# A change to a kernel

A Trainium2 kernel in raw Bass. Each change is traced through the code before it is run; then its result is given, and at the end why.

## The inputs

From the reference program:

~~~python
D_MODEL = 1024
BATCH = 1
SEQ = 1024
DEPTH = 1
CHUNK = 64
HEAD_DIM = 64
A_Q_HEADS = 8
A_KV_HEADS = 2
A_GROUP = A_Q_HEADS // A_KV_HEADS
A_WINDOW = 128
A_BAND = A_WINDOW // CHUNK
B_HEADS = 8
B_LEFT_CHUNKS = 8
B_BAND = B_LEFT_CHUNKS + 1
B_REL_CLIP = 256
T5_BUCKETS = 32
T5_MAX_DIST = 128
D_FF = 4 * D_MODEL
EPS = 1e-6
SCALE = HEAD_DIM ** -0.5
NEG = -1e30
A_Q_W = A_Q_HEADS * HEAD_DIM
A_KV_W = A_KV_HEADS * HEAD_DIM
B_W = B_HEADS * HEAD_DIM
MIX_W = A_Q_W + B_W
IN_W = A_Q_W + 2 * A_KV_W + 3 * B_W
kernel_name = "hybrid_swa_sink_chunked_relbias_block"
_drawn_inputs = setup_inputs
def setup_inputs(seed: int = 0) -> dict:
    key = jax.random.key(seed)
    ks = jax.random.split(key, 14)
    f32 = jnp.float32
    nrm = lambda k, shp, sc: jax.random.normal(k, shp, f32) * sc
    return {
        "x": nrm(ks[0], (BATCH, SEQ, D_MODEL), 1.0),
        "w_in": nrm(ks[1], (DEPTH, D_MODEL, IN_W), D_MODEL ** -0.5),
        "b_in": nrm(ks[2], (DEPTH, IN_W), 0.02),
        "w_out": nrm(ks[3], (DEPTH, MIX_W, D_MODEL), MIX_W ** -0.5),
        "sinks": nrm(ks[4], (DEPTH, A_Q_HEADS), 0.5),
        "t5_bias": nrm(ks[5], (T5_BUCKETS, A_Q_HEADS), 0.2),
        "rel_table": nrm(ks[6], (DEPTH, 2 * B_REL_CLIP + 1, B_HEADS), 0.2),
        "g_pre_mix": 1.0 + nrm(ks[7], (DEPTH, D_MODEL), 0.05),
        "g_post_mix": 1.0 + nrm(ks[8], (DEPTH, D_MODEL), 0.05),
        "g_pre_mlp": 1.0 + nrm(ks[9], (DEPTH, D_MODEL), 0.05),
        "g_post_mlp": 1.0 + nrm(ks[10], (DEPTH, D_MODEL), 0.05),
        "w_up": nrm(ks[11], (DEPTH, D_MODEL, D_FF), D_MODEL ** -0.5),
        "w_down": nrm(ks[12], (DEPTH, D_FF, D_MODEL), D_FF ** -0.5),
    }
def setup_inputs(seed=0):
    import zlib
    import numpy as np
    out = dict(_drawn_inputs(seed))
    spreads = {}
    factors = {'sinks': 8.0}
    for name, (base, spread) in spreads.items():
        noise = np.random.default_rng([zlib.crc32(name.encode()), seed]).standard_normal(out[name].shape)
        drawn = base * np.exp(spread * noise) if base else spread * noise
        out[name] = __import__('jax').numpy.asarray(drawn.astype(out[name].dtype))
    for name, factor in factors.items():
        out[name] = (out[name] * factor).astype(out[name].dtype)
    return out
~~~

## The kernel

This version passes the check below. Parts that the changes do not touch are left out, as marked.

~~~python
import math
from contextlib import ExitStack
import numpy as np
import concourse.bass as bass
from concourse import mybir
P = 128
D = 1024
SEQ = 1024
T = SEQ // P
KT = D // P
HD = 64
FF = 4 * D
CHUNK = 64
EPS = 1e-6
SCALE = HD ** -0.5
NEG = -1e30
NPROJ = 18
AK, AV, BV, BQ, BK = 4, 5, 6, 10, 14
FC = 256
NCH = FF // FC
A_KEYS, B_KEYS = 2, 5
LA, LB = 384, 768
UNITS = 2 * T
F32 = mybir.dt.float32
F32R = mybir.dt.float32r
ALU = mybir.AluOpType
ACT = mybir.ActivationFunctionType
def t5_runs():
    rel = np.arange(LA) - 255
    n = np.abs(rel)
    large = 8 + (np.log(np.maximum(n, 1).astype(np.float32) / np.float32(8)) / np.float32(math.log(16))
                 * np.float32(8)).astype(np.int32)
    b = np.where(rel > 0, 16, 0) + np.where(n < 8, n, np.minimum(large, 15))
    cuts = [0] + [j for j in range(1, LA) if b[j] != b[j - 1]] + [LA]
    return [(cuts[r], cuts[r + 1], int(b[cuts[r]])) for r in range(len(cuts) - 1)]
def build(nc, x, w_in, b_in, w_out, sinks, t5, rel, g_pre_mix, g_post_mix, g_pre_mlp, g_post_mlp,
          w_up, w_down, out):
    ctx = ExitStack()
    base = -(-nc.sbuf_base // 64) * 64
    def sb(name, kb, shape, dt=F32):
        return nc.alloc_sbuf_tensor_at(name, shape, dt, offset=base + int(kb * 1024))
    def sem(name):
        return ctx.enter_context(nc.semaphore(name))
    with ctx:
# ... lines 45 to 50 left out
        h1_lo = sb("h1_lo", 128, [P, KT, SEQ], F32R)
        relrow = sb("relrow", 172, [8, 520])
        brow = sb("brow", 175, [8, LB])
        t5row = sb("t5row", 178, [8, 32])
        arow = sb("arow", 179, [8, LA])
        wo_hi = sb("wo_hi", 0, [P, KT, D], F32R)
        wo_lo = sb("wo_lo", 32, [P, KT, D], F32R)
        qst = sb("qst", 96, [P, 2, 2, SEQ])
        vst = sb("vst", 112, [P, 2, T, P])
        bias = sb("bias", 120, [P, 2, 2, B_KEYS * P])
        prob_a = sb("prob_a", 130, [P, 4, A_KEYS * P])
        prob_b = sb("prob_b", 130, [P, 3, B_KEYS * P])
        probT = sb("probT", 137.5, [P, 4, B_KEYS * P])
        v_tok = sb("v_tok", 147.5, [P, 5, T, P])
        mix = sb("mix", 168, [P, KT, SEQ])
        wo_raw = sb("wo_raw", 200, [P, D])
        h2_hi = sb("h2_hi", 64, [P, KT, SEQ], F32R)
        h2_lo = sb("h2_lo", 96, [P, KT, SEQ], F32R)
        xr = sb("xr", 128, [P, 2, D])
        hs = sb("hs", 136, [P, 2, D])
# ... lines 71 to 88 left out
        ident = sb("ident", 206.5, [P, P])
        small = sb("small", 207, [P, 160])
        bcol = small[:, 0:18]
        g1 = small[:, 18:26]
        g2 = small[:, 26:34]
        sink = small[:, 34:42]
        ss1, std1, var1, ya1, rs1 = (small[:, 42 + 8 * n:50 + 8 * n] for n in range(5))
        nmax = small[:, 82:84]
        rsum = small[:, 86:88]
        esink = small[:, 88:90]
        rinv = small[:, 90:92]
        ss2, std2, var2, ya2, rs2 = (small[:, 92 + 4 * n:96 + 4 * n] for n in range(5))
        den = small[:, 112:114]
        epsc = small[:, 114:115]
        scol = small[:, 116:134]
        pairsink = small[:, 134:138]
        spare = small[:, 138:141]
        ps = ctx.enter_context(nc.psum_tensor("ps", [P, 8, 512], F32))
        def two(b):
            return ps[:, b:b + 2, :].rearrange("p b n -> p (b n)")
        def score_bank(n, group_a):
            return ps[:, n % 4, :] if group_a else two(2 * (n % 2))
        def prob_of(n, group_a):
            return prob_a[:, n % 4] if group_a else prob_b[:, n % 3]
        def blocks(ap):
            return ap.rearrange("p (k n) -> p k n", n=P)
        bdram = nc.dram_tensor("bias_rows", (8, LA + LB), F32).ap()
        a_rep = nc.dram_tensor("bias_a_rep", (8, P, LA), F32).ap()
        b_rep = nc.dram_tensor("bias_b_rep", (8, P, LB), F32).ap()
        x1_dram = nc.dram_tensor("x1_rows", (SEQ, D), F32).ap()
# ... lines 119 to 145 left out
        s_vd = sem("v_stored_by_dve")
        s_stage = [sem(f"pair_staged{n}") for n in range(2)]
        s_zero = sem("query_zeros_ready")
        s_vst = [sem(f"pair_values_staged{n}") for n in range(2)]
        s_bl = [sem(f"bias_landed{n}") for n in range(2)]
        s_bm = sem("bias_masked")
        s_qk = sem("scores_ready")
        s_nm = sem("negmax_ready")
        s_exp = sem("exp_ready")
        s_es = sem("sink_exp_ready")
        s_den = sem("denominator_ready")
        s_ri = sem("rowsum_inverted")
        s_p = sem("probs_ready")
        s_pt = sem("probs_transposed")
        s_pta = sem("probsT_by_act")
        s_ptd = sem("probsT_by_dve")
        s_pv = sem("pv_done")
        s_mix = sem("mix_stored")
        s_wo = sem("wo_landed")
        s_wohi = sem("wo_hi_ready")
# ... lines 166 to 203 left out
        def rstd(dve, chain, done, ss, std, var, ya, rs):
            nc.vector.tensor_scalar(var, ss, 1.0 / D, EPS, ALU.mult, ALU.add).then_inc(chain, 1)
            nc.vector.reciprocal(ya, std).then_inc(chain, 1)
            dve.wait_ge(chain, done + 2)
            nc.vector.tensor_tensor(rs, ya, ya, ALU.mult).then_inc(chain, 1)
            dve.wait_ge(chain, done + 3)
            nc.vector.tensor_tensor(rs, rs, var, ALU.mult).then_inc(chain, 1)
            dve.wait_ge(chain, done + 4)
            nc.vector.tensor_scalar(rs, rs, -0.5, 1.5, ALU.mult, ALU.add).then_inc(chain, 1)
            dve.wait_ge(chain, done + 5)
            nc.vector.tensor_tensor(rs, rs, ya, ALU.mult).then_inc(chain, 1)
        STEP = 6
        block = ctx.enter_context(nc.Block())
        @block.sync
        def _(sp):
            def load_x(g):
                for t in (2 * g, 2 * g + 1):
                    sp.dma_start(x_all[:, t], x[t * P:(t + 1) * P, :]).then_inc(s_x[t], 16)
# ... lines 222 to 246 left out
            def stage_scores(p):
                s = p % 2
                for hh in range(2):
                    rows = 64 * (p // 2) if p < 4 else 64 * hh
                    sp.dma_start(qst[rows:rows + 64, s, hh],
                                 qkv[64 * hh:64 * hh + 64, p if p < 4 else BQ + p - 4]).then_inc(s_stage[s], 16)
                for hh in range(2):
                    h = 2 * (p % 4) + hh
                    rep, length, keys = (a_rep, LA, A_KEYS * P) if p < 4 else (b_rep, LB, B_KEYS * P)
                    sp.dma_start(bias[:, s, hh, 0:keys],
                                 bass.AP(rep.tensor, h * P * length + P - 1, [[length - 1, P], [1, keys]])
                                 ).then_inc(s_bl[s], 16)
            def stage_values(p):
                s, kv = p % 2, p // 2
                if p < 4:
                    for hh in range(2):
                        sp.dma_start(vst[:, s, :, 64 * hh:64 * hh + 64],
                                     v_tok[:, 0, :, 64 * kv:64 * kv + 64]).then_inc(s_vst[s], 16)
                else:
                    sp.dma_start(vst[:, s], v_tok[:, 1 + p - 4]).then_inc(s_vst[s], 16)
            sp.wait_ge(s_rep, 32)
# ... lines 268 to 276 left out
            for p in range(8):
                if p >= 4:
                    for n in range(2 * (p - 4) + 1, 2 * (p - 4) + 3):
                        sp.wait_ge(s_wolo, n)
                        if n < KT:
                            sp.dma_start(wo_raw[:], w_out[n * P:n * P + P, :]).then_inc(s_wo, 16)
                        else:
                            sp.dma_start(up_raw[:], w_up[0]).then_inc(s_up, 16)
                            sp.dma_start(gy[:], bass.AP(g_post_mix.tensor, 0, [[0, P], [1, D]])).then_inc(s_gy, 16)
# ... lines 286 to 303 left out
            def load_up(c):
                sp.wait_ge(s_uphi, c)
                sp.wait_ge(s_uplo, c)
                sp.dma_start(up_raw[:], w_up[bass.ds(c, 1)].rearrange("a p k n -> (a p) k n")).then_inc(s_up, 16)
            def load_dn(c):
                sp.wait_ge(s_dnhi, c)
                sp.wait_ge(s_dnlo, c)
                sp.dma_start(dn_raw[:], w_down[bass.ds(c, 1)].rearrange("a p k n -> (a p) k n")
                             ).then_inc(s_dn, 16)
# ... lines 313 to 332 left out
            sp.wait_ge(s_out, 16 * T)
        @block.gpsimd
        def _(pool):
            nc.gpsimd.memset(ident[:], 0.0).then_inc(s_id, 1)
            pool.wait_ge(s_id, 1)
            nc.gpsimd.affine_select(out=ident[:], in_=ident[:], compare_op=ALU.not_equal, fill=1.0, base=0,
                                    pattern=[[-1, P]], channel_multiplier=1).then_inc(s_id, 1)
            pool.wait_ge(s_tab, 32)
            for lo, hi, b in t5_runs():
                last = nc.gpsimd.tensor_scalar(arow[:, lo:hi], t5row[:, b:b + 1].to_broadcast([8, hi - lo]),
                                               -1.0, None, ALU.mult)
            last.then_inc(s_rows, 1)
            nc.gpsimd.tensor_scalar(brow[:, 0:384], relrow[:, 0:1].to_broadcast([8, 384]), -1.0, None,
                                    ALU.mult)
            nc.gpsimd.tensor_scalar(brow[:, 384:LB], relrow[:, 1:385], -1.0, None, ALU.mult
                                    ).then_inc(s_rows, 1)
            pool.wait_ge(s_proj, NPROJ)
            for p in range(8):
                s = p % 2
                if p >= 2:
                    pool.wait_ge(s_pv, UNITS * (p - 1))
                if p < 4:
                    rows = 64 - 64 * (p // 2)
                    nc.gpsimd.memset(qst[rows:rows + 64, s], 0.0).then_inc(s_zero, 1)
                else:
                    nc.gpsimd.memset(qst[64:128, s, 0], 0.0).then_inc(s_zero, 1)
                pool.wait_ge(s_bl[s], 32 * (p // 2 + 1))
                if p < 4:
                    nc.gpsimd.memset(bias[0:64, s, :, 0:64], -NEG)
                    nc.gpsimd.memset(bias[0:64, s, :, 192:256], -NEG)
                    nc.gpsimd.memset(bias[64:128, s, :, 0:128], -NEG).then_inc(s_bm, 1)
                else:
                    nc.gpsimd.memset(bias[0:64, s, :, 576:640], -NEG)
                    nc.gpsimd.memset(bias[64:128, s, :, 0:64], -NEG).then_inc(s_bm, 1)
            for t in range(T):
                s = t % 2
                pool.wait_ge(s_of, t + 1)
                pool.wait_ge(s_xf[s], 16 * (t // 2 + 1))
                nc.gpsimd.tensor_tensor(y[:, t], y[:, t], xf[:, s], ALU.add).then_inc(s_o, 1)
        @block.scalar
        def _(act):
            act.wait_ge(s_ch1, 1)
            nc.scalar.activation(spare[:, 2:3], epsc, ACT.Sqrt).then_inc(s_warm, 1)
            def sums_of_squares(g):
                for t in (2 * g, 2 * g + 1):
                    act.wait_ge(s_x[t], 16)
                    if t:
                        act.wait_ge(s_ss1, t)
                    nc.scalar.activation(two(6), x_all[:, t], ACT.Square, accum_out=ss1[:, t:t + 1]
                                         ).then_inc(s_ss1, 1)
                act.wait_ge(s_ss1, 2 * g + 2)
                nc.scalar.activation(std1[:, 2 * g:2 * g + 2], ss1[:, 2 * g:2 * g + 2], ACT.Sqrt, bias=epsc,
                                     scale=1.0 / D).then_inc(s_std1, 1)
            def h1_hi_tiles(g):
                for t in (2 * g, 2 * g + 1):
                    act.wait_ge(s_t1, t + 1)
                    nc.scalar.activation(h1_hi[:, :, t * P:(t + 1) * P], blocks(two(2 * (t % 2))), ACT.Copy
                                         ).then_inc(s_h1hi, 1)
            def win_hi_tile(s, landed):
                act.wait_ge(s_win[s], landed)
                for k in range(KT):
                    last = nc.scalar.activation(win_hi[:, s, k], win_raw[:, s, k], ACT.Copy, scale=g1[:, k:k + 1])
                last.then_inc(s_winhi, 1)
            sums_of_squares(0)
# ... lines 397 to 407 left out
            with act.Fori(0, NPROJ // 2 - 1) as i:
                for s in range(2):
                    act.wait_ge(s_proj, 2 * i + s + 1)
                    nc.scalar.activation(qkv[:, 2 * i + s, :], two(4 + 2 * s), ACT.Identity,
                                         bias=bcol[:, bass.ds(2 * i + s, 1)],
                                         scale=scol[:, bass.ds(2 * i + s, 1)]).then_inc(s_pev, 1)
                    win_hi_tile(s, 16 * i + 32)
            for j in range(NPROJ - 2, NPROJ):
                act.wait_ge(s_proj, j + 1)
                nc.scalar.activation(qkv[:, j, :], two(4 + 2 * (j % 2)), ACT.Identity,
                                     bias=bcol[:, j:j + 1], scale=scol[:, j:j + 1]).then_inc(s_pev, 1)
            for v in range(5):
                act.wait_ge(s_vt, 2 * v + 1)
                nc.scalar.activation(v_tok[:, v, 0:4, :].rearrange("p t d -> p (t d)"), ps[:, 2 * (v % 2), :],
                                     ACT.Copy).then_inc(s_va, 1)
            def attention(base, group_a, first_pair):
                w = A_KEYS if group_a else B_KEYS
                def exp(n):
                    t, hh = (n % UNITS) // 2, n % 2
                    c0 = (w - min(t + 1, w)) * P
                    act.wait_ge(s_nm, base + n + 1)
                    nc.scalar.activation(prob_of(n, group_a)[:, c0:w * P], prob_of(n, group_a)[:, c0:w * P], ACT.Exp,
                                         bias=nmax[:, hh:hh + 1], scale=-1.0,
                                         accum_out=rsum[:, hh:hh + 1]).then_inc(s_exp, 1)
                    if group_a:
                        nc.scalar.activation(esink[:, hh:hh + 1], pairsink[:, 2 * (n // UNITS) + hh:
                                                                           2 * (n // UNITS) + hh + 1],
                                             ACT.Exp, bias=nmax[:, hh:hh + 1], scale=-1.0).then_inc(s_es, 1)
                def store_mix(n):
                    t, hh, pair = (n % UNITS) // 2, n % 2, n // UNITS
                    if hh == 1 and t % 4 == 3:
                        g = t // 4
                        act.wait_ge(s_pv, base + n + 1)
                        nc.scalar.activation(
                            mix[:, first_pair + pair + (0 if group_a else 4), g * 512:g * 512 + 512],
                            ps[:, 6 + g, :], ACT.Copy).then_inc(s_mix, 1)
                exp(0)
                for n in range(2 * UNITS):
                    t, hh, pair = (n % UNITS) // 2, n % 2, n // UNITS
                    nk = min(t + 1, w)
                    if n + 1 < 2 * UNITS:
                        exp(n + 1)
                    act.wait_ge(s_pt, base + n + 1)
                    half = nk // 2 * P
                    nc.scalar.activation(probT[:, n % 4, half:nk * P], ps[:, 5, 0:nk * P - half], ACT.Copy
                                         ).then_inc(s_pta, 1)
                    if n >= 3:
                        store_mix(n - 3)
                    if not group_a and hh == 0:
                        kt, q = 2 * (first_pair + pair) + t // 4, t % 4
                        cols = slice(q * 256, q * 256 + 256)
                        if q == 0:
                            act.wait_ge(s_wo, 16 * (kt + 1))
                        nc.scalar.activation(wo_hi[:, kt, cols], wo_raw[:, cols], ACT.Copy).then_inc(s_wohi, 1)
                store_mix(2 * UNITS - 1)
            with act.Fori(0, 2) as i:
                attention(2 * UNITS * i, True, 2 * i)
            with act.Fori(0, 2) as i:
                attention(4 * UNITS + 2 * UNITS * i, False, 2 * i)
            def mix_hi(t, s):
                nc.scalar.activation(mixr_hi[:, s], mix[:, :, bass.ts(t, P)], ACT.Copy).then_inc(s_mh, 1)
            def h2_hi_tile(t):
                act.wait_ge(s_t2, t + 1)
                nc.scalar.activation(h2_hi[:, :, bass.ts(t, P)], blocks(two(4)), ACT.Copy).then_inc(s_h2hi, 1)
            def out_norm(t, s, between, before_h):
                act.wait_ge(s_y, t + 1)
                nc.scalar.activation(two(6), two(2 * s), ACT.Square, accum_out=ss2[:, s:s + 1]).then_inc(s_ssq, 1)
                act.wait_ge(s_ssq, 2 * t + 1)
                nc.scalar.activation(std2[:, s:s + 1], ss2[:, s:s + 1], ACT.Sqrt, bias=epsc, scale=1.0 / D
                                     ).then_inc(s_std2, 1)
                between()
                act.wait_ge(s_x1, t + 1)
                nc.scalar.activation(two(6), xr[:, s], ACT.Square, accum_out=ss2[:, 2 + s:3 + s]).then_inc(s_ssq, 1)
                act.wait_ge(s_ssq, 2 * t + 2)
                nc.scalar.activation(std2[:, 2 + s:3 + s], ss2[:, 2 + s:3 + s], ACT.Sqrt, bias=epsc, scale=1.0 / D
                                     ).then_inc(s_std2, 1)
                before_h()
                act.wait_ge(s_ch2, STEP * (2 * t + 2))
                nc.scalar.activation(hs[:, s], xr[:, s], ACT.Copy, scale=rs2[:, 2 + s:3 + s]).then_inc(s_h, 1)
            def nothing():
                pass
            def up_hi_chunk(c, dst=up_hi):
                act.wait_ge(s_up, 16 * (c + 1))
                for k in range(KT):
                    last = nc.scalar.activation(dst[:, k], up_raw[:, k], ACT.Copy, scale=g2[:, k:k + 1])
                last.then_inc(s_uphi, 1)
            act.wait_ge(s_mix, 16)
# ... lines 495 to 502 left out
                    def other_tiles():
                        mix_hi(t + 2, s)
                        h2_hi_tile(t - 2)
                    out_norm(t, s, other_tiles, nothing)
            def last_tiles():
                h2_hi_tile(T - 4)
                act.wait_ge(s_wofree, 1)
                up_hi_chunk(0)
# ... lines 511 to 513 left out
            def dn_hi_chunk(c):
                act.wait_ge(s_dn, 16 * (c + 1))
                nc.scalar.activation(dn_hi[:], dn_raw[:], ACT.Copy).then_inc(s_dnhi, 1)
            def u_hi_banks(c, slot, banks=range(4)):
                for b in banks:
                    blk, ft = b // 2, b % 2
                    act.wait_ge(s_ub, 4 * c + b + 1)
                    nc.scalar.activation(relu[:, b % 2], ps[:, b, :], ACT.Relu).then_inc(s_relu, 1)
                    act.wait_ge(s_usq, 4 * c + b + 1)
                    nc.scalar.activation(u_hi[slot][:, ft, blk * 512:blk * 512 + 512], usq[:, b % 2], ACT.Copy
                                         ).then_inc(s_uhi, 1)
# ... lines 525 to 529 left out
            def mlp_step(c, slot, last_up):
                if not isinstance(c, int) or c > 0:
                    act.wait_ge(s_d, T * c)
                dn_hi_chunk(c)
                if slot is not None:
                    u_hi_banks(c + 1, slot)
                if not last_up:
                    act.wait_ge(s_ub, 4 * (c + 2))
                    up_hi_chunk(c + 2)
# ... lines 539 to 545 left out
            for t in range(T):
# ... lines 547 to 549 left out
                act.wait_ge(s_ssf, t + 1)
                nc.scalar.activation(std1[:, t:t + 1], ss1[:, t:t + 1], ACT.Sqrt, bias=epsc, scale=1.0 / D
                                     ).then_inc(s_stdf, 1)
        @block.vector
        def _(dve):
# ... lines 555 to 559 left out
            def win_lo_tile(s, ready):
                dve.wait_ge(s_winhi, ready)
                for k in range(KT):
                    last = nc.vector.scalar_tensor_tensor(
                        out=win_lo[:, s, k], in0=win_raw[:, s, k], scalar=g1[:, k:k + 1],
                        in1=win_hi[:, s, k].bitcast(F32), op0=ALU.mult, op1=ALU.subtract)
                last.then_inc(s_winlo, 1)
            def normalize_x(g):
                two_cols = slice(2 * g, 2 * g + 2)
                dve.wait_ge(s_std1, g + 1)
                rstd(dve, s_ch1, 1 + STEP * g, ss1[:, two_cols], std1[:, two_cols], var1[:, two_cols],
                     ya1[:, two_cols], rs1[:, two_cols])
                dve.wait_ge(s_ch1, 1 + STEP * (g + 1))
                for t in (2 * g, 2 * g + 1):
                    nc.vector.tensor_scalar(x_all[:, t], x_all[:, t], rs1[:, t:t + 1], None, ALU.mult
                                            ).then_inc(s_xn, 1)
            def h1_lo_tiles(g):
                for t in (2 * g, 2 * g + 1):
                    dve.wait_ge(s_h1hi, t + 1)
                    cols = slice(t * P, (t + 1) * P)
                    nc.vector.tensor_tensor(h1_lo[:, :, cols], blocks(two(2 * (t % 2))),
                                            h1_hi[:, :, cols].bitcast(F32), ALU.subtract).then_inc(s_h1lo, 1)
# ... lines 582 to 598 left out
            for v in range(5):
                dve.wait_ge(s_vt, 2 * v + 2)
                nc.vector.tensor_copy(v_tok[:, v, 4:8, :].rearrange("p t d -> p (t d)"), ps[:, 2 * (v % 2) + 1, :]
                                      ).then_inc(s_vd, 1)
            def attention(base, group_a, first_pair):
                w = A_KEYS if group_a else B_KEYS
                def scores(n):
                    t, hh, pair = (n % UNITS) // 2, n % 2, n // UNITS
                    c0, c1 = (w - min(t + 1, w)) * P, w * P
                    if n % UNITS == 0:
                        dve.wait_ge(s_bm, first_pair + pair + (1 if group_a else 5))
                    slots = 4 if group_a else 3
                    if n >= slots:
                        dve.wait_ge(s_pt, base + n - slots + 1)
                    dve.wait_ge(s_qk, base + n + 1)
                    nc.vector.memset(spare[:, n % 2:n % 2 + 1], 0.0)
                    nc.vector.tensor_tensor_reduce(
                        prob_of(n, group_a)[:, c0:c1], score_bank(n, group_a)[:, 0:c1 - c0], bias[:, pair, hh, c0:c1], 1.0,
                        pairsink[:, 2 * pair + hh:2 * pair + hh + 1] if group_a else 3.0e38, ALU.add, ALU.min,
                        nmax[:, hh:hh + 1]).then_inc(s_nm, 1)
                def denominator(n):
                    hh = n % 2
                    dve.wait_ge(s_exp, base + n + 1)
                    if group_a:
                        dve.wait_ge(s_es, base + n + 1)
                        nc.vector.tensor_tensor(den[:, hh:hh + 1], rsum[:, hh:hh + 1], esink[:, hh:hh + 1],
                                                ALU.add).then_inc(s_den, 1)
                    else:
                        nc.vector.reciprocal(rinv[:, hh:hh + 1], rsum[:, hh:hh + 1]).then_inc(s_ri, 1)
                def normalize(n):
                    hh = n % 2
                    c0, c1 = (w - min((n % UNITS) // 2 + 1, w)) * P, w * P
                    if group_a:
                        dve.wait_ge(s_den, base + n + 1)
                        nc.vector.reciprocal(rinv[:, hh:hh + 1], den[:, hh:hh + 1]).then_inc(s_ri, 1)
                    dve.wait_ge(s_ri, base + n + 1)
                    nc.vector.tensor_scalar(prob_of(n, group_a)[:, c0:c1], prob_of(n, group_a)[:, c0:c1], rinv[:, hh:hh + 1],
                                            None, ALU.mult).then_inc(s_p, 1)
                def copy_transposed(n):
                    nk = min((n % UNITS) // 2 + 1, w)
                    half = nk // 2 * P
                    if nk > 1:
                        dve.wait_ge(s_pt, base + n + 1)
                        nc.vector.tensor_copy(probT[:, n % 4, 0:half], ps[:, 4, 0:half]).then_inc(s_ptd, 1)
                if group_a:
                    nc.vector.tensor_copy(pairsink[:], sink[:, bass.ds(2 * first_pair, 4)]).then_inc(s_psink, 1)
                    dve.wait_ge(s_psink, base_body[0] + 1)
                    nc.vector.memset(spare[:, 2:3], 0.0)
                scores(0)
                scores(1)
                denominator(0)
                normalize(0)
                for n in range(2 * UNITS):
                    t, hh, pair = (n % UNITS) // 2, n % 2, n // UNITS
                    if n + 2 < 2 * UNITS:
                        scores(n + 2)
                    if n + 1 < 2 * UNITS:
                        denominator(n + 1)
                    copy_transposed(n)
                    if n + 1 < 2 * UNITS:
                        normalize(n + 1)
                    if not group_a and hh == 0:
                        kt, q = 2 * (first_pair + pair) + t // 4, t % 4
                        cols = slice(q * 256, q * 256 + 256)
                        dve.wait_ge(s_wohi, 4 * kt + q + 1)
                        last = nc.vector.tensor_tensor(wo_lo[:, kt, cols], wo_raw[:, cols],
                                                       wo_hi[:, kt, cols].bitcast(F32), ALU.subtract)
                        if q == 3:
# ... lines 667 to 669 left out
            with dve.Fori(0, 2) as i:
                base_body[0] = i
                attention(2 * UNITS * i, True, 2 * i)
            with dve.Fori(0, 2) as i:
                attention(4 * UNITS + 2 * UNITS * i, False, 2 * i)
            def mix_lo(t, s):
                dve.wait_ge(s_mh, t + 1)
                nc.vector.tensor_tensor(mixr_lo[:, s], mix[:, :, bass.ts(t, P)], mixr_hi[:, s].bitcast(F32),
                                        ALU.subtract).then_inc(s_ml, 1)
            def h2_lo_tile(t):
                dve.wait_ge(s_h2hi, t + 1)
                cols = bass.ts(t, P)
                nc.vector.tensor_tensor(h2_lo[:, :, cols], blocks(two(4)), h2_hi[:, :, cols].bitcast(F32),
                                        ALU.subtract).then_inc(s_h2lo, 1)
            def out_norm(t, s, landed, between, before_rstd):
# ... lines 685 to 687 left out
                dve.wait_ge(s_ch2, 2 * STEP * t + STEP)
                if not isinstance(t, int) or t >= 2:
                    dve.wait_ge(s_t2, t - 1)
                nc.vector.scalar_tensor_tensor(out=hs[:, s], in0=two(2 * s), scalar=rs2[:, one], in1=gy[:],
# ... lines 692 to 694 left out
                dve.wait_ge(s_xr[s], landed)
                nc.vector.tensor_tensor(xr[:, s], xr[:, s], hs[:, s], ALU.add).then_inc(s_x1, 1)
                before_rstd()
                dve.wait_ge(s_std2, 2 * t + 2)
                rstd(dve, s_ch2, 2 * STEP * t + STEP, ss2[:, two_], std2[:, two_], var2[:, two_], ya2[:, two_],
                     rs2[:, two_])
            def nothing():
                pass
            def up_lo_k(k, c=0, hi=up_hi, lo=up_lo):
                if k == 0:
                    dve.wait_ge(s_uphi, c + 1)
                last = nc.vector.scalar_tensor_tensor(
                    out=lo[:, k], in0=up_raw[:, k], scalar=g2[:, k:k + 1], in1=hi[:, k].bitcast(F32),
                    op0=ALU.mult, op1=ALU.subtract)
                if k == KT - 1:
                    last.then_inc(s_uplo, 1)
            def dn_lo_chunk(c):
                dve.wait_ge(s_dnhi, c + 1)
                nc.vector.tensor_tensor(dn_lo[:], dn_raw[:], dn_hi[:].bitcast(F32), ALU.subtract
                                        ).then_inc(s_dnlo, 1)
# ... lines 715 to 723 left out
            def last_tiles():
                h2_lo_tile(T - 4)
                for k in range(KT):
                    up_lo_k(k)
# ... lines 728 to 730 left out
            h2_lo_tile(T - 1)
            def u_banks(c, slot, banks=range(4), first=False):
                for b in banks:
                    blk, ft, r = b // 2, b % 2, b % 2
                    cols = slice(blk * 512, blk * 512 + 512)
                    dve.wait_ge(s_relu, 4 * c + b + 1)
                    nc.vector.tensor_tensor(usq[:, r], relu[:, r], relu[:, r], ALU.mult).then_inc(s_usq, 1)
                    dve.wait_ge(s_uhi, 4 * c + b + 1)
                    nc.vector.tensor_tensor(u_lo[slot][:, ft, cols], usq[:, r], u_hi[slot][:, ft, cols].bitcast(F32),
                                            ALU.subtract).then_inc(s_ulo, 1)
            def y_tiles(c, first, prefetch):
                for t in range(T):
                    dve.wait_ge(s_d, T * c + t + 1)
                    src = two(4 + 2 * (t % 2))
                    if first:
                        nc.vector.tensor_copy(y[:, t], src).then_inc(s_yadd, 1)
                    else:
                        nc.vector.tensor_tensor(y[:, t], src, y[:, t], ALU.add).then_inc(s_yadd, 1)
                    if prefetch and 2 <= t < 2 + KT // 2:
                        up_lo_k(2 * t - 4, c + 2)
                        up_lo_k(2 * t - 3, c + 2)
# ... lines 752 to 772 left out
            def finish(t):
                one = slice(t, t + 1)
                dve.wait_ge(s_stdf, t + 1)
                rstd(dve, s_chf, STEP * t, ss1[:, one], std1[:, one], var1[:, one], ya1[:, one], rs1[:, one])
                dve.wait_ge(s_chf, STEP * t + STEP)
                nc.vector.scalar_tensor_tensor(out=y[:, t], in0=y[:, t], scalar=rs1[:, one], in1=gf[:],
                                               op0=ALU.mult, op1=ALU.mult).then_inc(s_of, 1)
            for t in range(T):
                dve.wait_ge(s_d, T * (NCH - 1) + t + 1)
                nc.vector.tensor_tensor(y[:, t], two(4 + 2 * (t % 2)), y[:, t], ALU.add).then_inc(s_yadd, 1)
                if t >= 1:
                    finish(t - 1)
            finish(T - 1)
        @block.tensor
        def _(pe):
            def three(out, w_hi_, w_lo_, x_hi_, x_lo_, start, stop):
                pe.matmul(out, w_hi_, x_hi_, start=start, stop=False)
                pe.matmul(out, w_hi_, x_lo_, start=False, stop=False)
                return pe.matmul(out, w_lo_, x_hi_, start=False, stop=stop)
            def x_transposes(g):
                for t in (2 * g, 2 * g + 1):
                    pe.wait_ge(s_xn, t + 1)
                    if t >= 2:
                        pe.wait_ge(s_h1hi, t - 1)
                        pe.wait_ge(s_h1lo, t - 1)
                    for k in range(KT):
                        last = pe.transpose(ps[:, 2 * (t % 2) + k // 4, (k % 4) * P:(k % 4) * P + P],
                                            x_all[:, t, k * P:(k + 1) * P], ident[:])
                    last.then_inc(s_t1, 1)
            def project(s, blk, ks=range(KT)):
                cols = slice(blk * 512, blk * 512 + 512)
                for k in ks:
                    last = three(ps[:, 4 + 2 * s + blk, :], win_hi[:, s, k], win_lo[:, s, k],
                                 h1_hi[:, k, cols], h1_lo[:, k, cols], k == 0, k == KT - 1)
                return last
# ... lines 808 to 833 left out
            for v in range(5):
                for half in range(2):
                    if v >= 2:
                        pe.wait_ge((s_va, s_vd)[half], v - 1)
                    for q in range(4):
                        t = 4 * half + q
                        last = pe.transpose(ps[:, 2 * (v % 2) + half, q * P:(q + 1) * P], qkv[:, AV + v, t * P:(t + 1) * P],
                                            ident[:])
                    last.then_inc(s_vt, 1)
            pe.wait_ge(s_va, 5)
            pe.wait_ge(s_vd, 5)
            def attention(base, copies, group_a, first_pair, landed, values_landed):
                w = A_KEYS if group_a else B_KEYS
                ahead = 4 if group_a else 2
                def scores(n):
                    t, hh, pair = (n % UNITS) // 2, n % 2, n // UNITS
                    nk = min(t + 1, w)
                    if n % UNITS == 0:
                        pe.wait_ge(s_stage[pair], landed)
                        pe.wait_ge(s_zero, first_pair + pair + (1 if group_a else 5))
                    if n >= ahead:
                        pe.wait_ge(s_nm, base + n - ahead + 1)
                    first = (t + 1 - nk) * P
                    for c in range(0, nk * P, 512):
                        c1 = min(c + 512, nk * P)
                        keys = slice(first + c, first + c1)
                        last = pe.matmul(score_bank(n, group_a)[:, c:c1], qst[:, pair, hh, t * P:(t + 1) * P],
                                         qkv[:, AK, keys] if group_a else
                                         qkv[:, bass.ds(BK + first_pair + pair, 1), keys].rearrange("p a n -> p (a n)"),
                                         start=True, stop=True)
                    last.then_inc(s_qk, 1)
                def transposes(n):
                    nk = min((n % UNITS) // 2 + 1, w)
                    c0 = (w - nk) * P
                    pe.wait_ge(s_p, base + n + 1)
                    for k in range(nk):
                        bank, at = (4, k) if k < nk // 2 else (5, k - nk // 2)
                        last = pe.transpose(ps[:, bank, at * P:(at + 1) * P],
                                            prob_of(n, group_a)[:, c0 + k * P:c0 + (k + 1) * P], ident[:])
                    last.then_inc(s_pt, 1)
                def weigh(m):
                    t, pair = m % T, m // T
                    nk = min(t + 1, w)
                    if t == 0:
                        pe.wait_ge(s_vst[pair], values_landed)
                    for k in range(nk):
                        key = t + 1 - nk + k
                        for hh in range(2):
                            last = pe.matmul(ps[64 * hh:64 * hh + 64, 6 + t // 4, (t % 4) * P:(t % 4) * P + P],
                                             vst[:, pair, key, 64 * hh:64 * hh + 64],
                                             probT[:, (2 * m + hh) % 4, k * P:(k + 1) * P],
                                             start=(k == 0), stop=(k == nk - 1))
                    last.then_inc(s_pv, 2)
                def copied(n):
                    pe.wait_ge(s_pta, base + n + 1)
                    if (n % UNITS) // 2 > 0:
                        pe.wait_ge(s_ptd, copies + n - 2 * (n // UNITS + 1) + 1)
                for n in range(3):
                    scores(n)
                for m in range(UNITS):
                    if m < UNITS - 1:
                        scores(2 * m + 3)
                    if m >= 1:
                        copied(2 * m - 1)
                    transposes(2 * m)
                    if m < UNITS - 2:
                        scores(2 * m + 4)
                    copied(2 * m)
                    transposes(2 * m + 1)
                    if m >= 1:
                        weigh(m - 1)
                copied(2 * UNITS - 1)
                weigh(UNITS - 1)
            per_body = 2 * UNITS - 4
            with pe.Fori(0, 2) as i:
                attention(2 * UNITS * i, per_body * i, True, 2 * i, 32 * i + 32, 32 * i + 32)
            with pe.Fori(0, 2) as i:
                attention(4 * UNITS + 2 * UNITS * i, 2 * per_body + per_body * i, False, 2 * i,
                          64 + 32 * i + 32, 64 + 16 * i + 16)
            def out_tile(t, s, low_first=False):
                pe.wait_ge(s_mh, t + 1)
                pe.wait_ge(s_ml, t + 1)
                if low_first:
                    for blk in range(2):
                        for k in range(KT):
                            last = pe.matmul(ps[:, 2 * s + blk, :], mixr_hi[:, s, k],
                                             wo_lo[:, k, blk * 512:blk * 512 + 512], start=(k == 0), stop=False)
                    last.then_inc(s_wofree, 1)
                    for blk in range(2):
                        for k in range(KT):
                            cols = slice(blk * 512, blk * 512 + 512)
                            pe.matmul(ps[:, 2 * s + blk, :], mixr_hi[:, s, k], wo_hi[:, k, cols],
                                      start=False, stop=False)
                            last = pe.matmul(ps[:, 2 * s + blk, :], mixr_lo[:, s, k], wo_hi[:, k, cols],
                                             start=False, stop=(k == KT - 1))
                else:
                    for blk in range(2):
                        cols = slice(blk * 512, blk * 512 + 512)
                        for k in range(KT):
                            last = three(ps[:, 2 * s + blk, :], mixr_hi[:, s, k], mixr_lo[:, s, k],
                                         wo_hi[:, k, cols], wo_lo[:, k, cols], k == 0, k == KT - 1)
                last.then_inc(s_y, 1)
            def h_transposes(t, s):
                pe.wait_ge(s_h, t + 1)
                if not isinstance(t, int) or t > 0:
                    pe.wait_ge(s_h2hi, t)
                    pe.wait_ge(s_h2lo, t)
                for k in range(KT):
                    last = pe.transpose(two(4)[:, k * P:(k + 1) * P], hs[:, s, k * P:(k + 1) * P], ident[:])
                last.then_inc(s_t2, 1)
# ... lines 944 to 956 left out
            h_transposes(T - 4, 0)
            out_tile(T - 1, 1, low_first=True)
            h_transposes(T - 3, 1)
            def up_bank(c, b, hi, lo):
                blk, ft = b // 2, b % 2
                cols = slice(blk * 512, blk * 512 + 512)
                fc = slice(ft * P, ft * P + P)
                for k in range(KT):
                    last = three(ps[:, b, :], hi[:, k, fc], lo[:, k, fc],
                                 h2_hi[:, k, cols], h2_lo[:, k, cols], k == 0, k == KT - 1)
                last.then_inc(s_ub, 1)
            def up(c, hi=up_hi, lo=up_lo):
                pe.wait_ge(s_uphi, c + 1)
                pe.wait_ge(s_uplo, c + 1)
                for b in range(4):
                    pe.wait_ge(s_relu, 4 * (c - 1) + b + 1)
                    up_bank(c, b, hi, lo)
            def down(c, slot):
                pe.wait_ge(s_dnhi, c + 1)
                pe.wait_ge(s_dnlo, c + 1)
                for t in range(T):
                    if t >= 2:
                        pe.wait_ge(s_yadd, T * c + t - 1)
                    if t % (T // 2) == 0:
                        pe.wait_ge(s_uhi, 4 * c + (2 if t == 0 else 4))
                        pe.wait_ge(s_ulo, 4 * c + (2 if t == 0 else 4))
                    for blk in range(2):
                        cols = slice(blk * 512, blk * 512 + 512)
# ... lines 985 to 1012 left out
def kernel(x, w_in, b_in, w_out, sinks, t5_bias, rel_table, g_pre_mix, g_post_mix, g_pre_mlp, g_post_mlp,
# ... lines 1014 to 1019 left out
    def tiles(w, rows, cols):
        k, n = w.shape
        return w.reshape(k // rows, rows, n // cols, cols).transpose(2, 1, 0, 3)
# ... lines 1023 to 1040 left out
    for name, v in arrays.items():
        v = _np.ascontiguousarray(v)
        feed[f"in_{name}"] = v
        args[name] = nc.dram_tensor(f"in_{name}", v.shape, _mybir.dt.from_np(v.dtype), kind="ExternalInput").ap()
    out = nc.dram_tensor("out_x", (SEQ, D), _mybir.dt.from_np(_np.dtype("float32")), kind="ExternalOutput").ap()
# ... lines 1046 to 1049 left out
~~~

## The check

Each version is built for the chip and then run in the instruction-level simulator with its race detector on. The run must end, and the outputs must be finite and agree with the reference within bounds. A version can fail by a data race, a semaphore race, a deadlock, NaN or inf, wrong values, a read of memory that it has not written, or a refusal by the build. The simulator fills memory that was never written with NaN and refuses most reads of bytes that still belong to an earlier tile.

## Change 1, to the kernel above

~~~diff
--- before.py
+++ after.py
@@ -57,8 +57,10 @@
         wo_lo = sb("wo_lo", 32, [P, KT, D], F32R)
         qst = sb("qst", 96, [P, 2, 2, SEQ])
         vst = sb("vst", 112, [P, 2, T, P])
-        bias = sb("bias", 120, [P, 2, 2, B_KEYS * P])
-        prob_a = sb("prob_a", 130, [P, 4, A_KEYS * P])
+        bias_a = sb("bias_a", 123, [P, 2, 2, A_KEYS * P])
+        bias_b = sb("bias_b", 120, [P, 2, 2, B_KEYS * P])
+        score_a = sb("score_a", 127, [P, 4, A_KEYS * P + 1])
+        prob_a = sb("prob_a", 131.25, [P, 4, A_KEYS * P + 1])
         prob_b = sb("prob_b", 130, [P, 3, B_KEYS * P])
         probT = sb("probT", 137.5, [P, 4, B_KEYS * P])
         v_tok = sb("v_tok", 147.5, [P, 5, T, P])
@@ -95,10 +97,8 @@
         ss1, std1, var1, ya1, rs1 = (small[:, 42 + 8 * n:50 + 8 * n] for n in range(5))
         nmax = small[:, 82:84]
         rsum = small[:, 86:88]
-        esink = small[:, 88:90]
         rinv = small[:, 90:92]
         ss2, std2, var2, ya2, rs2 = (small[:, 92 + 4 * n:96 + 4 * n] for n in range(5))
-        den = small[:, 112:114]
         epsc = small[:, 114:115]
         scol = small[:, 116:134]
         pairsink = small[:, 134:138]
@@ -152,8 +152,6 @@
         s_qk = sem("scores_ready")
         s_nm = sem("negmax_ready")
         s_exp = sem("exp_ready")
-        s_es = sem("sink_exp_ready")
-        s_den = sem("denominator_ready")
         s_ri = sem("rowsum_inverted")
         s_p = sem("probs_ready")
         s_pt = sem("probs_transposed")
@@ -253,7 +251,7 @@
                 for hh in range(2):
                     h = 2 * (p % 4) + hh
                     rep, length, keys = (a_rep, LA, A_KEYS * P) if p < 4 else (b_rep, LB, B_KEYS * P)
-                    sp.dma_start(bias[:, s, hh, 0:keys],
+                    sp.dma_start((bias_a if p < 4 else bias_b)[:, s, hh],
                                  bass.AP(rep.tensor, h * P * length + P - 1, [[length - 1, P], [1, keys]])
                                  ).then_inc(s_bl[s], 16)
             def stage_values(p):
@@ -358,12 +356,12 @@
                     nc.gpsimd.memset(qst[64:128, s, 0], 0.0).then_inc(s_zero, 1)
                 pool.wait_ge(s_bl[s], 32 * (p // 2 + 1))
                 if p < 4:
-                    nc.gpsimd.memset(bias[0:64, s, :, 0:64], -NEG)
-                    nc.gpsimd.memset(bias[0:64, s, :, 192:256], -NEG)
-                    nc.gpsimd.memset(bias[64:128, s, :, 0:128], -NEG).then_inc(s_bm, 1)
+                    nc.gpsimd.memset(bias_a[0:64, s, :, 0:64], -NEG)
+                    nc.gpsimd.memset(bias_a[0:64, s, :, 192:256], -NEG)
+                    nc.gpsimd.memset(bias_a[64:128, s, :, 0:128], -NEG).then_inc(s_bm, 1)
                 else:
-                    nc.gpsimd.memset(bias[0:64, s, :, 576:640], -NEG)
-                    nc.gpsimd.memset(bias[64:128, s, :, 0:64], -NEG).then_inc(s_bm, 1)
+                    nc.gpsimd.memset(bias_b[0:64, s, :, 576:640], -NEG)
+                    nc.gpsimd.memset(bias_b[64:128, s, :, 0:64], -NEG).then_inc(s_bm, 1)
             for t in range(T):
                 s = t % 2
                 pool.wait_ge(s_of, t + 1)
@@ -426,13 +424,12 @@
                     t, hh = (n % UNITS) // 2, n % 2
                     c0 = (w - min(t + 1, w)) * P
                     act.wait_ge(s_nm, base + n + 1)
-                    nc.scalar.activation(prob_of(n, group_a)[:, c0:w * P], prob_of(n, group_a)[:, c0:w * P], ACT.Exp,
-                                         bias=nmax[:, hh:hh + 1], scale=-1.0,
+                    if group_a:
+                        src, dst = score_a[:, n % 4, c0:], prob_a[:, n % 4, c0:]
+                    else:
+                        src = dst = prob_b[:, n % 3, c0:]
+                    nc.scalar.activation(dst, src, ACT.Exp, bias=nmax[:, hh:hh + 1], scale=-1.0,
                                          accum_out=rsum[:, hh:hh + 1]).then_inc(s_exp, 1)
-                    if group_a:
-                        nc.scalar.activation(esink[:, hh:hh + 1], pairsink[:, 2 * (n // UNITS) + hh:
-                                                                           2 * (n // UNITS) + hh + 1],
-                                             ACT.Exp, bias=nmax[:, hh:hh + 1], scale=-1.0).then_inc(s_es, 1)
                 def store_mix(n):
                     t, hh, pair = (n % UNITS) // 2, n % 2, n // UNITS
                     if hh == 1 and t % 4 == 3:
@@ -448,9 +445,13 @@
                     if n + 1 < 2 * UNITS:
                         exp(n + 1)
                     act.wait_ge(s_pt, base + n + 1)
-                    half = nk // 2 * P
-                    nc.scalar.activation(probT[:, n % 4, half:nk * P], ps[:, 5, 0:nk * P - half], ACT.Copy
-                                         ).then_inc(s_pta, 1)
+                    if group_a:
+                        nc.scalar.activation(probT[:, n % 4, 0:nk * P], ps[:, 4 + n % 2, 0:nk * P], ACT.Copy
+                                             ).then_inc(s_pta, 1)
+                    else:
+                        half = nk // 2 * P
+                        nc.scalar.activation(probT[:, n % 4, half:nk * P], ps[:, 5, 0:nk * P - half], ACT.Copy
+                                             ).then_inc(s_pta, 1)
                     if n >= 3:
                         store_mix(n - 3)
                     if not group_a and hh == 0:
@@ -607,30 +608,24 @@
                     c0, c1 = (w - min(t + 1, w)) * P, w * P
                     if n % UNITS == 0:
                         dve.wait_ge(s_bm, first_pair + pair + (1 if group_a else 5))
-                    slots = 4 if group_a else 3
-                    if n >= slots:
-                        dve.wait_ge(s_pt, base + n - slots + 1)
+                    if group_a and n % UNITS < 4:
+                        nc.vector.tensor_copy(score_a[:, n % 4, w * P:], pairsink[:, 2 * pair + hh:2 * pair + hh + 1])
+                    if not group_a and n >= 3:
+                        dve.wait_ge(s_pt, base + n - 2)
                     dve.wait_ge(s_qk, base + n + 1)
                     nc.vector.memset(spare[:, n % 2:n % 2 + 1], 0.0)
                     nc.vector.tensor_tensor_reduce(
-                        prob_of(n, group_a)[:, c0:c1], score_bank(n, group_a)[:, 0:c1 - c0], bias[:, pair, hh, c0:c1], 1.0,
+                        (score_a[:, n % 4] if group_a else prob_b[:, n % 3])[:, c0:c1],
+                        score_bank(n, group_a)[:, 0:c1 - c0], (bias_a if group_a else bias_b)[:, pair, hh, c0:c1], 1.0,
                         pairsink[:, 2 * pair + hh:2 * pair + hh + 1] if group_a else 3.0e38, ALU.add, ALU.min,
                         nmax[:, hh:hh + 1]).then_inc(s_nm, 1)
-                def denominator(n):
+                def invert(n):
                     hh = n % 2
                     dve.wait_ge(s_exp, base + n + 1)
-                    if group_a:
-                        dve.wait_ge(s_es, base + n + 1)
-                        nc.vector.tensor_tensor(den[:, hh:hh + 1], rsum[:, hh:hh + 1], esink[:, hh:hh + 1],
-                                                ALU.add).then_inc(s_den, 1)
-                    else:
-                        nc.vector.reciprocal(rinv[:, hh:hh + 1], rsum[:, hh:hh + 1]).then_inc(s_ri, 1)
+                    nc.vector.reciprocal(rinv[:, hh:hh + 1], rsum[:, hh:hh + 1]).then_inc(s_ri, 1)
                 def normalize(n):
                     hh = n % 2
                     c0, c1 = (w - min((n % UNITS) // 2 + 1, w)) * P, w * P
-                    if group_a:
-                        dve.wait_ge(s_den, base + n + 1)
-                        nc.vector.reciprocal(rinv[:, hh:hh + 1], den[:, hh:hh + 1]).then_inc(s_ri, 1)
                     dve.wait_ge(s_ri, base + n + 1)
                     nc.vector.tensor_scalar(prob_of(n, group_a)[:, c0:c1], prob_of(n, group_a)[:, c0:c1], rinv[:, hh:hh + 1],
                                             None, ALU.mult).then_inc(s_p, 1)
@@ -646,15 +641,16 @@
                     nc.vector.memset(spare[:, 2:3], 0.0)
                 scores(0)
                 scores(1)
-                denominator(0)
+                invert(0)
                 normalize(0)
                 for n in range(2 * UNITS):
                     t, hh, pair = (n % UNITS) // 2, n % 2, n // UNITS
                     if n + 2 < 2 * UNITS:
                         scores(n + 2)
                     if n + 1 < 2 * UNITS:
-                        denominator(n + 1)
-                    copy_transposed(n)
+                        invert(n + 1)
+                    if not group_a:
+                        copy_transposed(n)
                     if n + 1 < 2 * UNITS:
                         normalize(n + 1)
                     if not group_a and hh == 0:
@@ -867,7 +863,10 @@
                     c0 = (w - nk) * P
                     pe.wait_ge(s_p, base + n + 1)
                     for k in range(nk):
-                        bank, at = (4, k) if k < nk // 2 else (5, k - nk // 2)
+                        if group_a:
+                            bank, at = 4 + n % 2, k
+                        else:
+                            bank, at = (4, k) if k < nk // 2 else (5, k - nk // 2)
                         last = pe.transpose(ps[:, bank, at * P:(at + 1) * P],
                                             prob_of(n, group_a)[:, c0 + k * P:c0 + (k + 1) * P], ident[:])
                     last.then_inc(s_pt, 1)
@@ -886,7 +885,7 @@
                     last.then_inc(s_pv, 2)
                 def copied(n):
                     pe.wait_ge(s_pta, base + n + 1)
-                    if (n % UNITS) // 2 > 0:
+                    if not group_a and (n % UNITS) // 2 > 0:
                         pe.wait_ge(s_ptd, copies + n - 2 * (n // UNITS + 1) + 1)
                 for n in range(3):
                     scores(n)
@@ -894,11 +893,14 @@
                     if m < UNITS - 1:
                         scores(2 * m + 3)
                     if m >= 1:
-                        copied(2 * m - 1)
+                        copied(2 * m - (2 if group_a else 1))
                     transposes(2 * m)
                     if m < UNITS - 2:
                         scores(2 * m + 4)
-                    copied(2 * m)
+                    if not group_a:
+                        copied(2 * m)
+                    elif m >= 1:
+                        copied(2 * m - 1)
                     transposes(2 * m + 1)
                     if m >= 1:
                         weigh(m - 1)
@@ -906,9 +908,9 @@
                 weigh(UNITS - 1)
             per_body = 2 * UNITS - 4
             with pe.Fori(0, 2) as i:
-                attention(2 * UNITS * i, per_body * i, True, 2 * i, 32 * i + 32, 32 * i + 32)
+                attention(2 * UNITS * i, 0, True, 2 * i, 32 * i + 32, 32 * i + 32)
             with pe.Fori(0, 2) as i:
-                attention(4 * UNITS + 2 * UNITS * i, 2 * per_body + per_body * i, False, 2 * i,
+                attention(4 * UNITS + 2 * UNITS * i, per_body * i, False, 2 * i,
                           64 + 32 * i + 32, 64 + 16 * i + 16)
             def out_tile(t, s, low_first=False):
                 pe.wait_ge(s_mh, t + 1)
~~~

### Trace

**Step 1. The diff in order.**
- Buffers: `bias` becomes `bias_a` (123 KiB) and `bias_b` (120). `score_a` (127) is new. `prob_a` moves to 131.25 with 257 columns.
- `small`: `esink` and `den` go. Semaphores `s_es` and `s_den` go.
- Sync: the bias DMA picks `bias_a` or `bias_b`. Pool: mask memsets are renamed.
- ACT: group A's Exp goes from `score_a` to `prob_a` including column 256, and the esink Exp goes. Group A's probT copy takes all columns from bank `4 + n % 2`.
- DVE: a sink copy into column 256 is added, the `s_pt` wait goes for group A, `denominator` becomes `invert`, and `copy_transposed` is for B only.
- PE: group A transposes use bank `4 + n % 2`. `copied` moves, drops `s_ptd` for A, and the `copies` bases change.

**Step 2. Bytes.** `bias_a` is 2·2·256·4 = 4096 B, so 123–127, with slot 0 at 123–125 and slot 1 at 125–127. `bias_b` is 10240 B: slot 0 at 120–125, slot 1 at 125–130. Each A slot lies inside the B slot of the same parity, as one slot did before. `score_a` is 4·257·4 = 4112 B, so 127–131.016. `prob_a` is 131.25–135.27. `prob_b` is 130–137.5 and `probT` starts at 137.5. Live A buffers do not overlap each other.

**Step 3. Does B staging land on live A data?** Pair 4 fills 120–125 while pair 3 uses 125–127 and `score_a` from 127; these are disjoint. Pair 5 fills 125–130, over `score_a` slots 0 to 2. Pool's masks for p=5 follow `pool.wait_ge(s_pv, UNITS * (p - 1))`, that is 64, when every A unit is weighed. The matching wait for the sync DMA is in lines left out. If that wait were only on pair 3's scores, Exp(30) could still be reading; this stays unseen and is not guessed at.

**Step 4. First use of the new bytes.** `score_a` lies partly over `h1_lo` (128–160). The first sink copy follows `dve.wait_ge(s_bm, ...)`, and Pool's memset follows `pool.wait_ge(s_proj, NPROJ)`. The projections have finished reading. Closed.

**Step 5. Is every column Exp reads written?** At n=0, c0=128: the reduce writes 128–255 and the copy writes 256. Exp reads 128–256. n=1,2,3 fill column 256 of the other slots, so n=4..15 find it in place. n=16..19 rewrite it for pair 1. `pairsink` is ready by `dve.wait_ge(s_psink, base_body[0] + 1)`. ACT waits on `s_nm`, incremented by the reduce after the copy; the Trainium skill's VectorE queue is strict FIFO. The reduce does not read the copied column, so no same-engine stale read arises.

**Step 6. Removed DVE wait on `s_pt`: who guards `score_a` reuse?** scores(n) overwrites the slot read by Exp(n−4). It is called in iteration n−2, after iteration n−3 called `invert(n-2)`, which waits `s_exp` for n−2. For n=4, Exp(2) is done, and Exp(0) with it. For n=16, Exp(14) is done and slot 0 was last read by Exp(12). For the next body, `invert(31)` has passed. Closed.

**Step 7. Who guards `prob_a` reuse now?** Exp(n+1) is issued after ACT's iteration n−1 wait `s_pt >= base + n`, so transposes(n−1) are done; only transposes(n−3) are needed. For n+1=4, transposes(2) are done and slot 0's reader is transposes(0). The body boundary has `s_pt >= base + 32`.

**Step 8. `nmax`, `rsum`, `rinv`.**
- scores(n+2) overwrites `nmax[hh]` after `invert(n)` waited for Exp(n). The esink reader is gone.
- Exp(n+1) overwrites `rsum` read by `invert(n-1)`. Exp(n+1) needs scores(n+1), from DVE iteration n−1, and `invert(n-1)` was in iteration n−2.
- `rinv` is written once per n, and `normalize` waits `s_ri` at base+n+1. The removed `s_den` and `s_es` waits guarded only values and readers that no longer exist, and the sink term now comes in through `accum_out`.

**Step 9. Values.** `nmax` still starts from the sink value through ALU.min. Column 256 gives exp(−pairsink+nmax), the former esink, so `rsum` equals the old `den`. Normalization covers c0:256 and the transposes stop at 256. The result is unchanged apart from summation order.

**Step 10. PE banks.** n=0 uses bank 4, n=1 bank 5. Could bank 4 still hold a projection? transposes(0) wait `s_p`, which depends on an Exp issued after ACT's evictions, in FIFO order. At m=1, `copied(0)` precedes transposes(2) and `copied(1)` precedes transposes(3). At m=15, `copied(28)` precedes transposes(30) and `copied(29)` precedes transposes(31). The end has `copied(31)`, covering both banks for the next body and for group B. DVE touches neither bank in A, and by `4 + n % 2` and the `copied` waits ACT and PE work in different banks.

**Step 11. probT.** weigh(m−1) needs copies 2m−2 and 2m−1; `copied(2m-1)` came first. weigh(15) follows `copied(31)`. ACT copy n overwrites slot n−4, read by weigh(m−2), which precedes transposes(2m) on PE; matmuls complete in program order, so `s_pt` covers it.

**Step 12. Counts and deadlock.** `s_ptd` now starts at zero for B. A B body has 32−4 = 28 increments, equal to `per_body`. At body 0, n=2: 0+2−2+1 = 1, right; n=31: 31−4+1 = 28; body 1 adds 28. For progress at A's m=0: scores 0..3 are issued, normalize(0) needs scores 0 and 1, and transposes(1) need scores(2). At general m, normalize(2m+1) needs scores(2m+2), issued in iteration m−1, and Exp(2m+1) needs copy 2m−1, whose transposes are already issued. No cycle. `store_mix(7)` in ACT iteration 10 needs weigh(3), issued at m=4 after `copied(7)`; no cycle.

**Step 13. A to B hand-over.** B's scores(0) write 132–132.5 KiB, over `prob_a` slots 0 and 1. `s_qk` at 65 comes from a PE matmul after all A transposes in program order, and `invert(31)` covers `score_a` above 130. B's `base + n - 2` equals the old base+n−3+1.

**Step 14. Legality.** The [P,1] copy and the 257-column Exp are SBUF fp32 at 4-byte addresses. The probT copy reads at most 256 columns of one bank.

**Step 15. Weighing.** The riskiest new access is `score_a` reuse without `s_pt`; `dve.wait_ge(s_exp, base + n + 1)` in `invert` closes it. What remains is the unseen wait before pair 5's bias DMA. No printed line shows a fault, so a pass is forecast, with a data race as the remaining possibility.

Verdict before the run: it passes the check (chance of passing: 87 in 100).

### Result

The version passed the check.

## Why change 1 passed

A near version failed with a data race:

~~~text
RaceCondition: Single-core race (core 0)
WRITE(bias_b_65) without proper synchronization with prior op READ(bias_a_64) which is DVE instruction #475, but this WRITE is only synchronized with DVE instructions through #467. The current op is SDMA packets on HWDGE queue of SP (qSPDynamicHW) engines 0,1,2,3,4,5,6,7,8,9,10,11,12,13,14,15 (#63 on engine 0).
[cut]
~~~

From that version to this one:

~~~diff
--- before.py
+++ after.py
@@ -58,8 +58,8 @@
         qst = sb("qst", 96, [P, 2, 2, SEQ])
         vst = sb("vst", 112, [P, 2, T, P])
-        bias_a = sb("bias_a", 120, [P, 2, 2, A_KEYS * P])
+        bias_a = sb("bias_a", 123, [P, 2, 2, A_KEYS * P])
         bias_b = sb("bias_b", 120, [P, 2, 2, B_KEYS * P])
-        score_a = sb("score_a", 124, [P, 4, A_KEYS * P + 1])
-        prob_a = sb("prob_a", 130, [P, 4, A_KEYS * P + 1])
+        score_a = sb("score_a", 127, [P, 4, A_KEYS * P + 1])
+        prob_a = sb("prob_a", 131.25, [P, 4, A_KEYS * P + 1])
         prob_b = sb("prob_b", 130, [P, 3, B_KEYS * P])
         probT = sb("probT", 137.5, [P, 4, B_KEYS * P])
~~~

The most fragile place is the hand-over from group A's bias tiles to group B's, which share bytes. Sync stages pair 4's `bias_b` slot 0 (120–125 KiB) while DVE may still be reducing pair 3 from `bias_a` slot 1.

The line that keeps them apart is `bias_a = sb("bias_a", 123, ...)`. Each A slot is 2 KiB, so slot 0 is 123–125, inside `bias_b` slot 0, and slot 1 is 125–127, inside `bias_b` slot 1. An A slot is therefore overwritten only by staging of its own parity. The old shared `bias` gave that by `bias[:, s, hh, 0:keys]`.

In the near version `bias_a` began at 120, so slot 1 was 122–124, within `bias_b` slot 0. Its message names a `bias_b` write on SP's queue against a `bias_a` read by DVE #475, ordered only through #467. All of `bias_a` then lay in 120–124 and `bias_b` slot 1 starts at 125, so the write was to slot 0; the read was likely pair 3's reduce. `score_a` at 124 also reached into slot 0, but the message does not name it.

The deciding rule comes from the code's offsets and the message: buffers sharing bytes must overlap only where the staging wait covers the earlier reader.

On a chip. No chip run of this version is shown, and a pass in the simulator leaves that open.

The trace in hindsight. The forecast was right, by the real cause. Step 2 decided it: "Each A slot lies inside the B slot of the same parity"; step 3 added that pair 4's 120–125 is disjoint from pair 3's 125–127. Recounted and holding: the 4112-byte tiles, 28 `s_ptd` increments per B body, and `copied(28)` before `transposes(30)`. Step 3 left open the unseen sync wait before pair 5's DMA, which covers 125–130, including `score_a` slots 0 and 1 and nearly all of 2; the pass settles that for the simulator only. It was named as a doubt, so the trace did not rest on it.

To carry over. When one double-buffered tile is split into two of different slot sizes that still share bytes, compute each slot's byte range and check that an early-staged slot overlaps only slots whose readers its wait covers.
